# A change to a kernel

A Trainium2 kernel in Tile. Each change is traced through the code before it is run; then its result is given, and at the end why.

## The inputs

From the reference program:

~~~python
D_MODEL = 2048
BATCH = 1
SEQ = 512
DEPTH = 1
H_A = 8
DQK_A = 128
DV_A = 256
D_A = H_A * DV_A
QK_A = H_A * DQK_A
CHUNK = 64
CONV_K = 4
H_B = 16
D_NOPE = 128
D_ROPE = 64
D_HQK = D_NOPE + D_ROPE
D_VB = 128
D_B = H_B * D_VB
Q_LORA = 512
KV_LORA = 512
Q_BLOCK = 128
ROPE_THETA = 10000.0
EPS = 1e-6
NEG_INF = -1e30
SPLIT_SIZES = (QK_A, QK_A, D_A, D_A, H_A, H_A, D_A, Q_LORA, KV_LORA, D_ROPE, D_B, D_MODEL, D_MODEL)
N_IN = sum(SPLIT_SIZES)
kernel_name = "hybrid_mlstm_mla_gated_block"
_drawn_inputs = setup_inputs
def setup_inputs(seed: int = 0) -> dict:
    key = jax.random.key(seed)
    ks = jax.random.split(key, 16)
    f32 = jnp.float32
    def nrm(k, shape, scale):
        return jax.random.normal(k, shape, f32) * scale
    x = nrm(ks[0], (BATCH, SEQ, D_MODEL), 1.0)
    positions = (jax.random.randint(ks[1], (BATCH, 1), 0, 1024, dtype=jnp.int32)
                 + jnp.arange(SEQ, dtype=jnp.int32)[None, :])
    norm_g = 1.0 + nrm(ks[2], (DEPTH, D_MODEL), 0.02)
    w_in = nrm(ks[3], (DEPTH, D_MODEL, N_IN), D_MODEL ** -0.5)
    kb1, kb2 = jax.random.split(ks[4])
    gate_bias = jnp.concatenate([nrm(kb1, (DEPTH, H_A), 0.1),
                                 jnp.linspace(3.0, 6.0, H_A, dtype=f32)[None, :] + nrm(kb2, (DEPTH, H_A), 0.1)], axis=-1)
    conv_w = nrm(ks[5], (DEPTH, CONV_K, 2 * QK_A), CONV_K ** -0.5)
    mlstm_norm_g = 1.0 + nrm(ks[6], (DEPTH, D_A), 0.02)
    w_a = nrm(ks[7], (DEPTH, D_A, D_MODEL), D_A ** -0.5)
    q_lat_g = 1.0 + nrm(ks[8], (DEPTH, Q_LORA), 0.02)
    kv_lat_g = 1.0 + nrm(ks[9], (DEPTH, KV_LORA), 0.02)
    w_uq = nrm(ks[10], (DEPTH, Q_LORA, H_B * D_HQK), Q_LORA ** -0.5)
    w_ukv = nrm(ks[11], (DEPTH, KV_LORA, H_B * (D_NOPE + D_VB)), KV_LORA ** -0.5)
    q_norm_g = 1.0 + nrm(ks[12], (DEPTH, D_HQK), 0.02)
    k_norm_g = 1.0 + nrm(ks[13], (DEPTH, D_HQK), 0.02)
    w_b = nrm(ks[14], (DEPTH, D_B, D_MODEL), D_B ** -0.5)
    w_out = nrm(ks[15], (DEPTH, D_MODEL, D_MODEL), D_MODEL ** -0.5)
    return {"x": x, "positions": positions, "norm_g": norm_g, "w_in": w_in, "gate_bias": gate_bias,
            "conv_w": conv_w, "mlstm_norm_g": mlstm_norm_g, "w_a": w_a, "q_lat_g": q_lat_g,
            "kv_lat_g": kv_lat_g, "w_uq": w_uq, "w_ukv": w_ukv, "q_norm_g": q_norm_g,
            "k_norm_g": k_norm_g, "w_b": w_b, "w_out": w_out}
def setup_inputs(seed=0):
    import zlib
    import numpy as np
    out = dict(_drawn_inputs(seed))
    spreads = {}
    factors = {'norm_g': 7.557,
     'mlstm_norm_g': 8.0,
     'q_lat_g': 8.0,
     'kv_lat_g': 8.0,
     'q_norm_g': 8.0,
     'k_norm_g': 8.0}
    for name, (base, spread) in spreads.items():
        noise = np.random.default_rng([zlib.crc32(name.encode()), seed]).standard_normal(out[name].shape)
        drawn = base * np.exp(spread * noise) if base else spread * noise
        out[name] = __import__('jax').numpy.asarray(drawn.astype(out[name].dtype))
    for name, factor in factors.items():
        out[name] = (out[name] * factor).astype(out[name].dtype)
    return out
~~~

## The kernel

This version passes the check below. Parts that the changes do not touch are left out, as marked.

~~~python
import math
from contextlib import ExitStack
from itertools import chain, islice
import numpy as np
import concourse.bass as bass
import concourse.tile as tile
from concourse import mybir
from concourse._compat import with_exitstack
F32 = mybir.dt.float32
F32R = mybir.dt.float32r
BF16 = mybir.dt.bfloat16
I32 = mybir.dt.int32
AF = mybir.ActivationFunctionType
ALU = mybir.AluOpType
AX = mybir.AxisListType
P = 128
S = 512
T = S // P
D = 2048
KD = D // P
EPS = 1e-6
MASKED = -1e30
H_A, DK_A, DV_A = 8, 128, 256
H_B, DN, DR, DVB = 16, 128, 64, 128
DHQ = DN + DR
LORA = 512
KL = LORA // P
OFF_QA, OFF_KA, OFF_VA, OFF_OA, OFF_IF, OFF_ZA = 0, 1024, 2048, 4096, 6144, 6160
OFF_C, OFF_ZB, OFF_GA, OFF_GB = 8208, 9296, 11344, 13392
NB_RAW, NB_W, NB_L, NB_A, NB_B, NB_HEAD, NB_T, NB_ACC, NB_AUX = 4, 3, 2, 15, 12, 17, 6, 5, 3
NB_X, NB_RING, NB_HI, NB_LO = 5, 8, 3, 2
KEYS_AHEAD, ATTN_STEP, LAST_STEP, MLSTM_STEP, OUT_AHEAD, G_AHEAD = 8000, 8830, (6570, 3500), 3400, 6000, 6
EARLY = {"lat", "c", "gz", "vh", "vl", "rope", "rk"}
# ... lines 34 to 41 left out
):
    nc = tc.nc
    V, A, G, PE, SP = nc.vector, nc.scalar, nc.gpsimd, nc.tensor, nc.sync
    cst = ctx.enter_context(tc.tile_pool(name="cst", bufs=1))
    sp = ctx.enter_context(tc.tile_pool(name="sp", bufs=4))
    tp = ctx.enter_context(tc.tile_pool(name="tp", bufs=NB_T))
    pa = ctx.enter_context(tc.tile_pool(name="pa", bufs=NB_ACC, space=bass.MemoryType.PSUM))
    pb = ctx.enter_context(tc.tile_pool(name="pb", bufs=NB_AUX, space=bass.MemoryType.PSUM))
    dp = ctx.enter_context(tc.tile_pool(name="dp", bufs=1, space=bass.MemoryType.DRAM))
    cst.tile([P, 168], F32, tag="pad", name="pad")
    pools = {}
    def open_pool(name, side="left"):
        guard = tc.tile_pool(name=name, bufs=1, side=side, reuse_waits="tile")
        pools[name] = (guard, guard.__enter__())
        return pools[name][1]
    def close_pool(name):
        pools.pop(name)[0].__exit__(None, None, None)
    uid = [0]
    def nm(s):
        uid[0] += 1
        return f"{s}_{uid[0]}"
    def const(shape, dt, name):
        return cst.tile(shape, dt, tag=name, name=name)
    big_pool = []
    def big(shape, dt, name):
        p, n = big_pool[name in EARLY and len(big_pool) > 1]
        return p.tile(shape, dt, tag="big", name=nm(name), bufs=n)
    def tmp(n, name, dt=F32):
        return tp.tile([P, 516], dt, tag="tmp", name=nm(name))[:, :n]
    def small(shape, name, bufs=None):
        return sp.tile(shape, F32, tag=name, name=nm(name), bufs=bufs)
    def acc():
        return pa.tile([P, 512], F32, tag="acc", name=nm("acc"))
    def aux():
        return pb.tile([P, 512], F32, tag="aux", name=nm("aux"))
    def f32(ap):
        return ap.bitcast(F32)
    def split(dst_hi, dst_lo, src):
        hi = A.copy(dst_hi, src)
        lo = V.tensor_tensor(dst_lo, src, f32(dst_hi), ALU.subtract)
        return hi, lo
    def split_scaled(dst_hi, dst_lo, src, scale):
        A.activation(dst_hi, src, AF.Copy, scale=scale)
        V.scalar_tensor_tensor(dst_lo, src, scale, f32(dst_hi), ALU.mult, ALU.subtract)
    def mm3(ps, lh, ll, rh, rl, start, stop):
        PE.matmul(ps, lh, rh, start=start, stop=False)
        PE.matmul(ps, lh, rl, start=False, stop=False)
        PE.matmul(ps, ll, rh, start=False, stop=stop)
    def rsqrt(dst, a, n):
        y = small([P, n], "rs_y")
        t = small([P, n], "rs_t")
        G.tensor_tensor(y, a, mhalf[:, :n], ALU.pow)
        G.tensor_tensor(t, a, y, ALU.mult)
        G.tensor_tensor(t, t, y, ALU.mult)
        G.tensor_scalar(t, t, -0.5, 1.5, ALU.mult, ALU.add)
        G.tensor_tensor(dst, t, y, ALU.mult)
# ... lines 98 to 101 left out
    def behind_parts(stack):
        for i in marks:
            stack.enter_context(tc.issue_after(i.ins))
    def behind_weights(both=False):
        stack = ExitStack()
        for i in (low[0], high[0]) if both else low:
            stack.enter_context(tc.issue_after(i.ins))
        return stack
    def load_w(src, col, width, kn, first=0):
        per = max(1, 512 // width)
        hi = lo = None
        for i in range(kn):
            k = (i + first) % kn
            if k % per == 0:
                wp = wpool[0]
                raw = wp.tile([P, per, width], F32, tag="raw", name=nm("raw"), bufs=NB_RAW)
                loads[0] = SP.dma_start(
                    raw,
                    src[k * P:(k + per) * P, col:col + width].rearrange("(r p) c -> p r c", p=P),
                )
                hi = wp.tile([P, per, width], F32R, tag="whi", name=nm("whi"), bufs=NB_W)
                lo = wp.tile([P, per, width], F32R, tag="wlo", name=nm("wlo"), bufs=NB_L)
                with ExitStack() as held:
                    if hold[0]:
                        hold[0] -= 1
                        behind_parts(held)
                    high[0], low[0] = split(hi, lo, raw)
            yield hi[:, k % per, :], lo[:, k % per, :]
    later = []
    def run_later():
        if later:
            later.pop(0)()
    def proj_tok(weights, width, lhs, kn, evac):
        ps = [acc() for _ in range(T)]
        for k, (wh, wl) in enumerate(weights):
            lh, ll = lhs(k)
            for t in range(T):
                mm3(ps[t][:, :width], lh[:, t * P:(t + 1) * P], ll[:, t * P:(t + 1) * P], wh, wl,
                    k == 0, k == kn - 1)
            run_later()
            if k < kn - 1:
                yield T * 3 * width
        for t in range(T):
            evac(t, ps[t][:, :width])
        yield T * 3 * width
    def proj_ch(weights, nsub, rhs, kn, evac):
        ps = [acc() for _ in range(nsub)]
        for k, (wh, wl) in enumerate(weights):
# ... lines 150 to 158 left out
        yield nsub * 3 * S
    def drain(gen):
        for _ in gen:
            pass
    balance = [0]
    def weave(main, filler):
        for want in main:
            balance[0] += want
            while balance[0] > 0:
                got = next(filler, None)
                if got is None:
                    balance[0] = 0
                    return drain(main)
                balance[0] -= got
# ... lines 173 to 177 left out
    def load_x(k):
        x_in[k] = tmp(512, "xr").rearrange("p (t c) -> p t c", t=T)
        SP.dma_start(x_in[k], x[0, :, k * P:(k + 1) * P].rearrange("(t p) c -> p t c", p=P))
    load_x(0)
    ident = const([P, P], F32, "ident")
# ... lines 183 to 188 left out
    H8 = KD // 2
    hN, a11, sh, sl, whole = {}, [], [], [], {}
    def make_h(k):
        xr = x_in.pop(k)
        ps = aux()
        for t in range(T):
            PE.transpose(ps[:, t * P:(t + 1) * P], xr[:, t, :], ident)
        hi = hp.tile([P, S], F32R, tag=f"hh{k}", name=nm("hh"))
        lo = hp.tile([P, S], F32R, tag=f"hl{k}", name=nm("hl"))
        split_scaled(hi, lo, ps, ng[:, k:k + 1])
        hT[k] = (hi, lo)
        half, j = divmod(k, H8)
        if half == 0:
            whole[j] = sap.tile([P, 2, S], F32, tag=f"sh{j}", name=nm("hn"))
# ... lines 203 to 205 left out
    def get_h(k):
        if k + 2 < KD and k + 2 not in hT:
            load_x(k + 2)
        if k + 1 < KD and k + 1 not in hT:
            make_h(k + 1)
        return hT[k]
# ... lines 212 to 214 left out
    cq_d = [dp.tile([P, 2, 512], F32, tag=f"cq{i}", name=f"cq{i}") for i in range(2)]
    ckv_d = [dp.tile([P, 2, 512], F32, tag=f"ckv{i}", name=f"ckv{i}") for i in range(2)]
    misc = const([P, T, 80], F32, "misc")
    in_turn = mybir.DependencyInfo(mybir.DependencyClass.NoSync, mybir.DependencyReason.DATA)
    copies = []
# ... lines 220 to 235 left out
    def load_c(col, gates):
        wp, n = wpool[0], 352 if gates else 368
        for k in range(KD):
            raw = wp.tile([P, 384], F32, tag="raw", name=nm("raw"), bufs=NB_RAW - 1)
            loads[0] = SP.dma_start(raw[:, :n], w_in[k * P:(k + 1) * P, col:col + n])
            hi = wp.tile([P, 384], F32R, tag="whi", name=nm("whi"), bufs=NB_W)
            lo = wp.tile([P, 384], F32R, tag="wlo", name=nm("wlo"), bufs=NB_L)
            split(hi[:, :n], lo[:, :n], raw[:, :n])
            if gates:
                split(hi[:, 352:368], lo[:, 352:368], wg_raw[:, k, :])
            yield hi[:, :368], lo[:, :368]
# ... lines 247 to 257 left out
    def spread_r():
        ps = aux()
        for t in range(T):
            dg = tmp(P, "diag")
            V.tensor_scalar(dg, ident, r[:, t:t + 1], None, ALU.mult)
            PE.matmul(ps[:, t * P:(t + 1) * P], ones, dg, start=True, stop=True)
        A.copy(rB, ps)
    htop_d = [dp.tile([P, 2, S], F32, tag=f"ht{k}", name=f"ht{k}") for k in range(H8)]
    def build(j):
        f = whole[j]
        sums, spills = [], []
        def normal():
            V.tensor_tensor(f, f, rB.unsqueeze(1).broadcast_to([P, 2, S]), ALU.mult)
        def parts():
            a = sap.tile([P, 2, 256], F32R, tag=f"a11_{j}", name=nm("a11"))
            b = tmp(512, "a21", F32R).rearrange("p (a c) -> p a c", a=2)
            for dst, n in ((a, 0), (b, 256)):
                split(dst[:, 0, :], dst[:, 1, :], f[:, 0, n:n + 256])
                spills.append((htop_d[j][:, :, n:n + 256], f32(dst)))
            hi = h8p.tile([P, S], F32R, tag=f"h8h{j}", name=nm("h8h"))
            lo = h8p.tile([P, S], F32R, tag=f"h8l{j}", name=nm("h8l"))
            split(hi, lo, f[:, 1, :])
            a11.append(a)
            hN[H8 + j] = (hi, lo)
        def combine():
            a, b = tmp(512, "s12"), tmp(512, "s34")
            s1, s2, s3, s4 = a[:, 0:256], a[:, 256:512], b[:, 0:256], b[:, 256:512]
            V.tensor_tensor(s1, f[:, 0, 256:512], f[:, 1, 256:512], ALU.add)
            V.tensor_tensor(s3, f[:, 0, 0:256], f[:, 0, 256:512], ALU.subtract)
            V.tensor_tensor(s2, s1, f[:, 0, 0:256], ALU.subtract)
            V.tensor_tensor(s4, f[:, 1, 0:256], s2, ALU.subtract)
            sums.extend((a, b))
        def split_sums():
            for spill in spills:
                SP.dma_start(*spill)
            hi = sap.tile([P, 4, 256], F32R, tag=f"sh{j}", name=nm("sh"))
            lo = sap.tile([P, 4, 256], F32R, tag=f"sl{j}", name=nm("sl"))
            for n, src in enumerate(sums):
                src = src.rearrange("p (a c) -> p a c", a=2)
                split(hi[:, 2 * n:2 * n + 2, :], lo[:, 2 * n:2 * n + 2, :], src)
            sh.append(hi)
            sl.append(lo)
# ... lines 300 to 331 left out
    for _ in proj_tok(load_c(OFF_C + 368, False), 368, get_h, KD, evac_c(1)):
# ... lines 333 to 338 left out
    def latent(i, src, gain):
        c = [big([P, 2, 512], F32, "c") for _ in range(2)]
        for n in range(2):
            SP.dma_start(c[n], src[n])
        yield
        for k in range(KL):
            ps = aux()
            for t in range(T):
                PE.transpose(ps[:, t * P:(t + 1) * P], c[t // 2][:, t % 2, k * P:(k + 1) * P], ident)
            lt = big([P, 2, S], F32R, "lat")
            split_scaled(lt[:, 0, :], lt[:, 1, :], ps, gain[:, k:k + 1])
            latT[i].append((lt[:, 0, :], lt[:, 1, :]))
            yield 2000
# ... lines 352 to 354 left out
    v_d = [[dp.tile([P, T, 512], F32, tag=f"v{n}{i}", name=f"v{n}{i}") for n in "hl"] for i in range(4)]
    o_d, z_d, ga_g, gb_g = [
        [dp.tile([P, T, 512], F32, tag=f"{n}{i}", name=f"{n}{i}") for i in range(4)] for n in ("od", "zd", "gga", "ggb")]
    def tanh_out(dst):
        def done(t, src, inner):
            o = src if inner else tmp(512, "ot")
            A.activation(o, src, AF.Tanh, scale=0.5)
            A.dma_start(dst[:, t, :], o)
        return done
    def silu_out(dst):
        def done(t, src, inner):
            o = tmp(512, "ot")
            A.activation(o, src, AF.Tanh, scale=0.5)
            V.scalar_tensor_tensor(o, o, 1.0, src, ALU.add, ALU.mult)
            A.dma_start(dst[:, t, :], o)
        return done
    def silu_out_ch(dst):
        def done(t, src, inner):
            o = tmp(512, "ot")
            A.activation(o, src, AF.Tanh, scale=0.5)
            V.scalar_tensor_tensor(o, o, 1.0, src, ALU.add, ALU.mult)
            n = (t // 2) * 256
            A.dma_start(dst[t % 2][:, :, n:n + 256], o.rearrange("p (s c) -> p s c", s=2))
        return done
    def split_out(dst):
        def done(t, src, inner):
            hi, lo = tmp(512, "oh", F32R), tmp(512, "ol", F32R)
            split(hi, lo, src)
            A.dma_start(dst[0][:, t, :], f32(hi))
            A.dma_start(dst[1][:, t, :], f32(lo))
        return done
    def strassen(jobs, comb):
        count = [0]
        def load(src, row, col, ring):
            if ring:
                q = count[0] % NB_RING
                count[0] += 1
                raw = st["rra" if q < NB_RING - 1 else "rrb"].tile([P, 2, 512], F32, tag=f"rr{q}", name=nm("rr"))
            else:
                raw = st["rx"].tile([P, 2, 512], F32, tag="rx", name=nm("rx"), bufs=NB_X)
            SP.dma_start(raw, src[row:row + 256, col:col + 512].rearrange("(r p) c -> p r c", p=P))
            return raw
        half = H8 * P
        def prep(c, p, j):
            src, col = c["src"], c["col"]
            x, ring = c["x"], c["ring"]
            row = j * 256
            def minus(dst, a, b):
                V.tensor_tensor(dst, a, b, ALU.subtract)
            if p == 0:
                x[j] = load(src, row, col, False)
            elif p == 1:
                ring[0, j] = load(src, row, col + 512, True)
                minus(x[j], ring[0, j], x[j])
            elif p == 2:
                ring[1, j] = load(src, half + row, col + 512, True)
                minus(x[j], ring[1, j], x[j])
            elif p == 4:
                minus(ring[1, j], ring[1, j], ring[0, j])
            elif p == 5:
                ring[2, j] = load(src, half + row, col, True)
            elif p == 6:
                minus(x[j], x[j], ring[2, j])
        def part(c, p, j):
            w = c["ring"][1 if p in (3, 4) else 2, j] if p in (3, 4, 5) else c["x"][j]
            hi = st["wh"].tile([P, 2, 512], F32R, tag="sthi", name=nm("wh"), bufs=NB_HI)
            lo = st["wl"].tile([P, 2, 512], F32R, tag="stlo", name=nm("wl"), bufs=NB_LO)
            marks[:] = split(hi, lo, w)
            c["w"] = c.get("w", []) + [(hi, lo)]
        def mult(c, p, j):
            ps = c["ps"]
            if j == 0:
                if p == 0:
                    ps["a"] = [acc(), acc()]
                elif p == 1:
                    ps["c"] = [acc(), acc()]
                elif p in (2, 6):
                    ps["b"] = [aux(), aux()]
                elif p == 4:
                    ps["d"] = [acc(), aux()]
            out = ps["acbcdab"[p]]
            hi, lo = c["w"].pop(0)
            for n in range(2):
                k = 2 * j + n
                lh, ll = comb(p, k)
                for i in range(4 if c["ch"] else 0):
                    o, ch = out[i // 2][:, (i % 2) * 256:(i % 2 + 1) * 256], slice(i * P, (i + 1) * P)
                    first = k == 0 and p not in (3, 5) and i % 2 == 0
                    PE.matmul(o, hi[:, n, ch], lh, start=first, stop=False, skip_group_check=True)
                    PE.matmul(o, hi[:, n, ch], ll, start=False, stop=False, skip_group_check=True)
                    PE.matmul(o, lo[:, n, ch], lh, start=False, stop=k == H8 - 1, skip_group_check=True)
                for i in range(0 if c["ch"] else 2):
                    tok = slice(i * P, (i + 1) * P)
                    first = k == 0 and p not in (3, 5)
                    cont = p in (3, 5)
                    PE.matmul(out[i], lh[:, tok], hi[:, n, :], start=first, stop=False, skip_group_check=cont)
                    PE.matmul(out[i], lh[:, tok], lo[:, n, :], start=False, stop=False, skip_group_check=cont)
                    PE.matmul(out[i], ll[:, tok], hi[:, n, :], start=False, stop=k == H8 - 1, skip_group_check=cont)
        def finish(c, p):
            ps, outs = c["ps"], c["outs"]
            def keep(name, src):
                c[name] = st["s15"].tile([P, 2, 512], F32, tag=name, name=nm(name))
                later.extend(lambda i=i: A.copy(c[name][:, i, :], src[i]) for i in range(2))
            def summed(i, t, n, a, b, op):
                o = tmp(512, "co")
                V.tensor_tensor(o, a, b, op)
                outs[n](t, o, True)
            if p == 0:
                keep("s1", ps["a"])
            elif p == 1:
                keep("s5", ps["c"])
            elif p in (2, 4):
                u, src = c["s1"], ps["b" if p == 2 else "d"]
                later.extend(lambda i=i: V.tensor_tensor(u[:, i, :], src[i], u[:, i, :], ALU.add) for i in range(2))
                if p == 4:
                    later.extend(lambda i=i: summed(i, 2 + i, 1, c["s5"][:, i, :], u[:, i, :], ALU.add) for i in range(2))
            elif p == 3:
                later.extend(lambda i=i: summed(i, i, 1, ps["c"][i], c["s1"][:, i, :], ALU.add) for i in range(2))
            elif p == 5:
                later.extend(lambda i=i: outs[0](i, ps["a"][i], False) for i in range(2))
            else:
                later.extend(lambda i=i: summed(i, 2 + i, 0, c["s1"][:, i, :], ps["b"][i], ALU.subtract) for i in range(2))
        steps = []
        for src, col, outs, ch in jobs:
            c = dict(src=src, col=col, outs=outs, ch=ch, x={}, ring={}, ps={})
            steps += [(c, p, j) for p in range(7) for j in range(H8 // 2)]
        prep(*steps[0])
        prep(*steps[1])
        part(*steps[0])
        for i in copies:
            tc.add_manual_dep(i.ins, marks[0].ins.name, in_turn, reason="first weights before the copies")
        for n, s in enumerate(steps):
            if n + 2 < len(steps):
                prep(*steps[n + 2])
            if n + 1 < len(steps):
                part(*steps[n + 1])
            mult(*s)
            run_later()
            if s[2] == H8 // 2 - 1:
                finish(s[0], s[1])
            yield 12 * 512
    def comb_h(p, k):
        while len(a11 if p == 0 else sh) <= k:
            run_later()
        if p == 0:
            return a11[k][:, 0, :], a11[k][:, 1, :]
        if p in (5, 6):
            n = slice((p - 5) * 256, (p - 4) * 256)
            return tuple(x[:, n] for x in hN[H8 + k])
        n = {1: 0, 2: 1, 3: 3, 4: 2}[p]
        return sh[k][:, n, :], sl[k][:, n, :]
    STP = ("rra", "rx", "wl", "wh", "rrb", "s15")
    st = {n: open_pool(n, "right") for n in STP}
    jobs = []
    gz_d = [dp.tile([P, 2, S], F32, tag=f"gz{p}", name=f"gz{p}") for p in range(8)]
    gz_pairs = [gz_d[2 * i:2 * i + 2] for i in range(4)]
    for off, dst, kind in ((OFF_OA, o_d, tanh_out), (OFF_ZA, z_d, silu_out), (OFF_GA, ga_g, tanh_out),
                           (OFF_GB, gb_g, tanh_out), (OFF_ZB, gz_pairs, silu_out_ch), (OFF_VA, v_d, split_out)):
        for i in range(2):
            jobs.append((w_in, off + 1024 * i, [kind(dst[2 * i]), kind(dst[2 * i + 1])], off == OFF_ZB))
    pos_f = const([P, T], F32, "pos_f")
    rq = const([P, 2, T, DR], F32, "rq")
    rqa, rqb = rq[:, 0], rq[:, 1]
    ssr = const([P, T], F32, "ssr")
    krope = const([P, T, DR], F32, "krope")
    def rope_setup():
# ... lines 521 to 528 left out
        MAGIC = 12582912.0
        V.tensor_scalar(jq, angf, float(np.float32(2.0 / math.pi)), MAGIC, ALU.mult, ALU.add)
        yield
        V.tensor_scalar(jq, jq, -MAGIC, None, ALU.add)
        rest = math.pi / 2
        parts = []
        for _ in range(4):
            m, e = math.frexp(rest)
            part = math.floor(m * 64) / 64 * 2.0 ** e
            parts.append(part)
            rest -= part
        parts.append(rest)
        for part in parts:
            V.scalar_tensor_tensor(angf, jq, -part, angf, ALU.mult, ALU.add)
            yield
        V.tensor_tensor(z2, angf, angf, ALU.mult)
        yield
        SC = [2.7557319e-06, -1.9841270e-04, 8.3333333e-03, -1.6666667e-01]
        CC = [-2.7557319e-07, 2.4801587e-05, -1.3888889e-03, 4.1666667e-02, -0.5]
# ... lines 548 to 587 left out
        def rope_tables(g, tab):
            ta, tb = tab[:, 0], tab[:, 1]
            g1 = g[:, 0:32].unsqueeze(1).broadcast_to([P, T, 32])
            g2 = g[:, 32:64].unsqueeze(1).broadcast_to([P, T, 32])
            G.tensor_tensor(ta[:, :, 0:32], cos_t, g1, ALU.mult)
            G.tensor_tensor(ta[:, :, 32:64], cos_t, g2, ALU.mult)
            V.scalar_tensor_tensor(tb[:, :, 0:32], sin_t, -1.0, g2, ALU.mult, ALU.mult)
            G.tensor_tensor(tb[:, :, 32:64], sin_t, g1, ALU.mult)
            return ta, tb
# ... lines 597 to 614 left out
    def normalised(src):
        def piece(t):
            x = tmp(512, "lx")
            SP.dma_start(x, src[t // 2][:, t % 2, :])
            return x
        ss = small([P, T], "ssl")
        for t in range(T):
            x = piece(t)
            yield
            yield
            A.activation(junk, x, AF.Square, accum_out=ss[:, t:t + 1])
        G.tensor_scalar(ss, ss, 1.0 / LORA, None, ALU.mult)
        ms = small([P, T], "msl")
        G.tensor_scalar(ms, msx, EPS, None, ALU.mult)
        G.tensor_tensor(ms, ms, ss, ALU.add)
        sc = small([P, T], "scl")
        rsqrt(sc, ms, T)
        for _ in range(4):
            yield
        for t in range(T):
            x = piece(t)
            yield
            yield
            V.tensor_scalar(x, x, sc[:, t:t + 1], None, ALU.mult)
            yield
            SP.dma_start(src[t // 2][:, t % 2, :], x)
    side = chain(rope_setup(), normalised(cq_d), normalised(ckv_d))
    lats = [latent(i, src, gain) for i, (src, gain) in enumerate(((cq_d, qlg), (ckv_d, kvlg)))]
    last = 28 * len(jobs) - 9
    for n, _ in enumerate(strassen(jobs, comb_h)):
        if n == last:
            close_pool("sap")
            wpool[0] = open_pool("wp")
            big_pool.extend((None, (open_pool("bpa"), NB_A)))
            for lat in lats:
                next(lat)
        elif n >= 28:
            with ExitStack() as held:
                behind_parts(held)
                next(side, None)
    assert next(side, None) is None
    hold[0] = 3
    while later:
        run_later()
    for n in reversed(STP):
        close_pool(n)
    big_pool[0] = (open_pool("bpb"), NB_B)
    htp = open_pool("htp", "right")
    for k in range(H8):
        ht = htp.tile([P, 2, S], F32R, tag=f"ht{k}", name=nm("ht"))
        SP.dma_start(f32(ht), htop_d[k])
        hN[k] = (ht[:, 0, :], ht[:, 1, :])
    def load_h(col):
        return load_w(w_in, col, 256, KD, first=H8)
    def get_n(k):
        return hN[(k + H8) % KD]
    gb_d = [dp.tile([P, 2, S], F32, tag=f"gb{p}", name=f"gb{p}") for p in range(8)]
    ga_d = [dp.tile([P, 2, S], F32, tag=f"ga{p}", name=f"ga{p}") for p in range(8)]
    def pair_proj(p, c):
        c["gz"] = big([P, 2, S], F32, "gz")
        SP.dma_start(c["gz"], gz_d[p])
        qn = big([P, T, 2, DN], F32, "qn")
        qr = tmp(512, "qr").rearrange("p (t u f) -> p t u f", t=T, u=2)
        ss = small([P, 2, T, 2], "ss")
        def evac_q(t, ps):
            pv = ps.rearrange("p (u f) -> p u f", u=2)
            A.copy(qn[:, t], pv[:, :, 0:DN])
            V.tensor_copy(qr[:, t], pv[:, :, DN:DHQ])
            for u in range(2):
                A.activation(junk[:, :DHQ], pv[:, u, :], AF.Square, accum_out=ss[:, 0, t, u:u + 1])
# ... lines 685 to 688 left out
        def evac_kv(t, ps):
            pv = ps.rearrange("p (u w f) -> p u w f", u=2, w=2)
            V.tensor_copy(kn[:, t], pv[:, :, 0, :])
            split(vh[:, t], vl[:, t], pv[:, :, 1, :])
            for u in range(2):
                A.activation(junk[:, :DN], pv[:, u, 0, :], AF.Square, accum_out=ss[:, 1, t, u:u + 1])
# ... lines 695 to 704 left out
        def ub(tab):
            return tab.unsqueeze(2).broadcast_to([P, T, 2, tab.shape[-1]])
# ... lines 707 to 714 left out
    qk_d = [dp.tile([P, 2, S], F32, tag=f"qk{h}", name=f"qk{h}") for h in range(H_A)]
    def block_qk(n):
        p, odd = divmod(n, 2)
        def evac(s, ps):
            x = tmp(512, "xq")
            A.copy(x, ps)
            A.dma_start(qk_d[2 * p + s][:, odd, :], x)
        yield from proj_ch(load_h((OFF_KA if odd else OFF_QA) + p * 256), 2, get_n, KD, evac)
    def halves(u):
        return slice(u * 64, u * 64 + 64), slice(64 - u * 64, 128 - u * 64)
    def rope_operands(c):
        ps = {}
# ... lines 727 to 731 left out
        hi = c["krh"] = big([P, 2, S], F32R, "krh")
        lo = c["krl"] = big([P, 2, S], F32R, "krl")
# ... lines 734 to 739 left out
    def transposed(src, scale, name):
        ps = aux()
        for t in range(T):
            PE.transpose(ps[:, t * P:(t + 1) * P], src(t), ident)
        o = big([P, 2, S], F32R, name)
        if scale is None:
            split(o[:, 0, :], o[:, 1, :], ps)
        else:
            split_scaled(o[:, 0, :], o[:, 1, :], ps, scale)
        return o
# ... lines 750 to 754 left out
        ps = aux()
# ... lines 756 to 778 left out
        ps = aux()
# ... lines 780 to 790 left out
        po = aux()
# ... lines 792 to 836 left out
        A.activation(e, e, AF.Exp, scale=-1.0)
# ... lines 838 to 854 left out
        ps = aux()
# ... lines 856 to 863 left out
        ps = aux()
# ... lines 865 to 869 left out
        ps = aux()
# ... lines 871 to 882 left out
    def reload(src, pool, dst, limit):
        g = []
        def fetch():
            p, n = divmod(len(g), 2)
            g.append(pool.tile([P, 2, S], F32R, tag="g", name=nm("g"), bufs=16))
            SP.dma_start(f32(g[-1][:, 1, :]), src[p][:, n, :])
        for _ in range(G_AHEAD):
            fetch()
        yield
        for k in range(KD):
            while len(g) < min(k + 1 + G_AHEAD, limit[0]):
                fetch()
            with behind_weights(True):
                split(g[k][:, 0, :], g[k][:, 1, :], f32(g[k][:, 1, :]))
            dst.append((g[k][:, 0, :], g[k][:, 1, :]))
            yield
    def lazily(g, rest):
        def get(k):
            while k + 1 >= len(g) and len(g) < KD:
                next(rest)
            return g[k]
        return get
    u_t = []
    def out_b(d):
        def evac(t, ps):
            u = u_t[d]
            V.scalar_tensor_tensor(u[:, t, :], u[:, t, :], 1.0, ps, ALU.add, ALU.mult)
        for k, want in enumerate(proj_tok(load_w(w_b, d * 512, 512, KD), 512, get_gb, KD, evac)):
            if k == (13 if d == 0 else 8):
                u_t.append(pools["up"][1].tile([P, T, 512], F32, tag=f"u{d}", name=f"u{d}"))
                SP.dma_start(u_t[d], gb_g[d])
            yield want
    def head_conv(h, c):
        xs, parts = [], []
# ... lines 917 to 924 left out
            def taps(j0, j1):
                for j in range(j0, j1):
                    V.scalar_tensor_tensor(b, xp[:, j:j + S], cw[:, k, j:j + 1], b, ALU.mult, ALU.add)
# ... lines 928 to 958 left out
    balance[0] = 0
    def ahead(only_begun=False):
        while blocks and (begun or not only_begun):
            begun[:] = [True]
            for want in blocks[0]:
                yield want
            del blocks[0], begun[:]
# ... lines 966 to 973 left out
    gp = open_pool("gp", "right")
    gB, ready = [], [12]
    rest = reload(gb_d, gp, gB, ready)
# ... lines 977 to 986 left out
    def with_start():
        for n, want in enumerate(islice(filler, 7)):
            if n < 5:
                next(start)
            yield want
# ... lines 992 to 1035 left out
    def head_mlstm(h, c):
        qT, kT, vh, vl = (c[n] for n in ("qT", "kT", "vh", "vl"))
        pt_a = [big([P, 2, S], F32R, "sta") for _ in range(2)]
        pt_b = big([P, 2, 2, 256], F32R, "stb")
        def dst(j):
            if j < 2:
                return c["wd"][j], pt_a[0][:, j, j * P:], pt_a[1][:, j, j * P:]
            o = (j - 2) * P
            return c["wd"][j], pt_b[:, 0, j - 2, o:], pt_b[:, 1, j - 2, o:]
# ... lines 1045 to 1076 left out
    def head_scale(h, c):
        num, rs, og = (c[n] for n in ("num", "rs", "og"))
        with behind_weights():
            for t in range(T):
                V.scalar_tensor_tensor(og[:, t, :], num[:, t, 0:256], rs[:, t:t + 1], og[:, t, :], ALU.mult, ALU.mult)
    def head_out(h, c):
        for s in range(2):
            ps = aux()
            for t in range(T):
                PE.transpose(ps[:, t * P:(t + 1) * P], c["og"][:, t, s * P:(s + 1) * P], ident)
            go = tmp(512, "go")
            A.activation(go, ps, AF.Copy, scale=mgh[:, 2 * h + s:2 * h + s + 1])
            SP.dma_start(ga_d[h][:, s, :], go)
        hs[h] = None
    def heads():
        conv = begin_conv(1)
        for h in range(H_A):
# ... lines 1094 to 1096 left out
            for n, want in enumerate(head_mlstm(h, hs[h])):
# ... lines 1098 to 1108 left out
                yield want
            drain(ahead)
        for _ in range(2):
            yield OUT_AHEAD
        head_scale(H_A - 1, hs[H_A - 1])
        for _ in range(2):
            yield OUT_AHEAD
        head_out(H_A - 1, hs[H_A - 1])
    def begin_conv(h):
        if h >= H_A:
            return iter(())
        conv = head_conv(h, hs[h])
        next(conv)
        return conv
    balance[0] = 0
    masks = head_masks(0, hs[0])
    for n, load in enumerate(head_load(0, hs[0])):
        next(start, None)
        if n > 2:
            next(masks, None)
        next(filler)
    for _ in range(3):
        next(filler)
    weave(heads(), filler)
    close_pool("bph")
    g2p = open_pool("g2p")
    drain(filler)
    gA = []
    get_ga = lazily(gA, reload(ga_d, g2p, gA, [KD]))
    yT = {}
    def transpose_y(k):
        ps = aux()
        for t in range(T):
            PE.transpose(ps[:, t * P:(t + 1) * P], u_t[k // 4][:, t, (k % 4) * P:(k % 4 + 1) * P], ident)
        y = gp.tile([P, 2, S], F32R, tag="g", name=nm("y"), bufs=16)
        split(y[:, 0, :], y[:, 1, :], ps)
        yT[k] = (y[:, 0, :], y[:, 1, :])
    for d in range(4):
        th = []
        def evac_a(t, ps, th=th, u=u_t[d]):
            th = th[0]
            V.scalar_tensor_tensor(th[:, t, :], th[:, t, :], 1.0, ps, ALU.add, ALU.mult)
            V.tensor_tensor(u[:, t, :], u[:, t, :], th[:, t, :], ALU.add)
        for k, _ in enumerate(proj_tok(load_w(w_a, d * 512, 512, KD), 512, get_ga, KD, evac_a)):
            if k == 8:
                th.append(g2p.tile([P, T, 512], F32, tag="gate", name=nm("gate"), bufs=1))
                SP.dma_start(th[0], ga_g[d])
        later.extend(lambda k=k: transpose_y(k) for k in range(4 * d, 4 * d + 4))
    def get_y(k):
        while k not in yT:
            run_later()
        return yT[k]
    for c0, width in ((0, 512), (512, 512), (1024, 512), (1536, 256), (1792, 256)):
        nb = slice(c0, c0 + width)
        def evac_out(t, ps, nb=nb):
            xo = tmp(nb.stop - nb.start, "xo")
            SP.dma_start(xo, x[0, t * P:(t + 1) * P, nb])
            V.scalar_tensor_tensor(xo, ps, 0.25, xo, ALU.mult, ALU.add)
            SP.dma_start(out[0, t * P:(t + 1) * P, nb], xo)
        drain(proj_tok(load_w(w_out, c0, width, KD), width, get_y, KD, evac_out))
    for name in ("g2p", "wp", "up", "gp"):
        close_pool(name)
_INS = ["x", "positions", "norm_g", "w_in", "gate_bias", "conv_w", "mlstm_norm_g", "w_a",
        "q_lat_g", "kv_lat_g", "w_uq", "w_ukv", "q_norm_g", "k_norm_g", "w_b", "w_out"]
_STACKED = {"w_in", "w_a", "w_uq", "w_ukv", "w_b", "w_out"}
def _constants():
    theta = np.float32(-math.log(10000.0)) * np.arange(0, DR, 2, dtype=np.float32) / np.float32(DR)
    freq = np.exp(theta.astype(np.float64)).astype(np.float32)
    i = np.arange(P)
    return {
        "ident_c": np.eye(P, dtype=np.float32),
        "tri_c": (i[:, None] <= i[None, :]).astype(np.float32),
        "mask_c": np.where(i[None, :] <= i[:, None], 0.0, MASKED).astype(np.float32),
        "freq_c": freq[None, :],
    }
def kernel(**inputs):
    import concourse.bacc as _bacc
    from concourse.bass_utils import run_bass_kernel_spmd as _run
    nc = _bacc.Bacc("TRN2", target_bir_lowering=False, num_devices=1, dynamic_dma_scratch_size=1024)
    arrays, args = {}, []
    for name in _INS:
# ... lines 1190 to 1194 left out
    for name, a in arrays.items():
        args.append(nc.dram_tensor(name, a.shape, mybir.dt.from_np(a.dtype), kind="ExternalInput").ap())
    args.append(nc.dram_tensor("out_0", (1, S, D), F32, kind="ExternalOutput").ap())
# ... lines 1198 to 1202 left out
~~~

## The check

Each version is built for the chip and then run in the instruction-level simulator with its race detector on. The run must end, and the outputs must be finite and agree with the reference within bounds. A version can fail by a data race, a semaphore race, a deadlock, NaN or inf, wrong values, a read of memory that it has not written, or a refusal by the build. The simulator fills memory that was never written with NaN and refuses most reads of bytes that still belong to an earlier tile. Tile gives a tile its slot at its first write; tiles of one tag take their slots in the order in which the code first writes them, while other ready work may be reordered; a deadlock over slots is found when the kernel is built.

## Change 1, to the kernel above

~~~diff
--- before.py
+++ after.py
@@ -383,22 +383,17 @@
             A.dma_start(dst[0][:, t, :], f32(hi))
             A.dma_start(dst[1][:, t, :], f32(lo))
         return done
-    def strassen(jobs, comb):
+    def strassen(jobs, comb, place, rows, nj):
         count = [0]
         def load(src, row, col, ring):
-            if ring:
-                q = count[0] % NB_RING
-                count[0] += 1
-                raw = st["rra" if q < NB_RING - 1 else "rrb"].tile([P, 2, 512], F32, tag=f"rr{q}", name=nm("rr"))
-            else:
-                raw = st["rx"].tile([P, 2, 512], F32, tag="rx", name=nm("rx"), bufs=NB_X)
+            count[0] += ring
+            raw = place("rr" if ring else "rx", count[0])
             SP.dma_start(raw, src[row:row + 256, col:col + 512].rearrange("(r p) c -> p r c", p=P))
             return raw
-        half = H8 * P
         def prep(c, p, j):
             src, col = c["src"], c["col"]
             x, ring = c["x"], c["ring"]
-            row = j * 256
+            row, row2 = rows(j)
             def minus(dst, a, b):
                 V.tensor_tensor(dst, a, b, ALU.subtract)
             if p == 0:
@@ -407,31 +402,24 @@
                 ring[0, j] = load(src, row, col + 512, True)
                 minus(x[j], ring[0, j], x[j])
             elif p == 2:
-                ring[1, j] = load(src, half + row, col + 512, True)
+                ring[1, j] = load(src, row2, col + 512, True)
                 minus(x[j], ring[1, j], x[j])
             elif p == 4:
                 minus(ring[1, j], ring[1, j], ring[0, j])
             elif p == 5:
-                ring[2, j] = load(src, half + row, col, True)
+                ring[2, j] = load(src, row2, col, True)
             elif p == 6:
                 minus(x[j], x[j], ring[2, j])
         def part(c, p, j):
             w = c["ring"][1 if p in (3, 4) else 2, j] if p in (3, 4, 5) else c["x"][j]
-            hi = st["wh"].tile([P, 2, 512], F32R, tag="sthi", name=nm("wh"), bufs=NB_HI)
-            lo = st["wl"].tile([P, 2, 512], F32R, tag="stlo", name=nm("wl"), bufs=NB_LO)
+            hi, lo = place("wh", 0), place("wl", 0)
             marks[:] = split(hi, lo, w)
             c["w"] = c.get("w", []) + [(hi, lo)]
         def mult(c, p, j):
             ps = c["ps"]
             if j == 0:
-                if p == 0:
-                    ps["a"] = [acc(), acc()]
-                elif p == 1:
-                    ps["c"] = [acc(), acc()]
-                elif p in (2, 6):
-                    ps["b"] = [aux(), aux()]
-                elif p == 4:
-                    ps["d"] = [acc(), aux()]
+                if p in (0, 1, 2, 4, 6):
+                    ps["acbcdab"[p]] = [bank() for bank in c["banks"]["acbcdab"[p]]]
             out = ps["acbcdab"[p]]
             hi, lo = c["w"].pop(0)
             for n in range(2):
@@ -442,18 +430,18 @@
                     first = k == 0 and p not in (3, 5) and i % 2 == 0
                     PE.matmul(o, hi[:, n, ch], lh, start=first, stop=False, skip_group_check=True)
                     PE.matmul(o, hi[:, n, ch], ll, start=False, stop=False, skip_group_check=True)
-                    PE.matmul(o, lo[:, n, ch], lh, start=False, stop=k == H8 - 1, skip_group_check=True)
+                    PE.matmul(o, lo[:, n, ch], lh, start=False, stop=k == 2 * nj - 1, skip_group_check=True)
                 for i in range(0 if c["ch"] else 2):
                     tok = slice(i * P, (i + 1) * P)
                     first = k == 0 and p not in (3, 5)
                     cont = p in (3, 5)
                     PE.matmul(out[i], lh[:, tok], hi[:, n, :], start=first, stop=False, skip_group_check=cont)
                     PE.matmul(out[i], lh[:, tok], lo[:, n, :], start=False, stop=False, skip_group_check=cont)
-                    PE.matmul(out[i], ll[:, tok], hi[:, n, :], start=False, stop=k == H8 - 1, skip_group_check=cont)
+                    PE.matmul(out[i], ll[:, tok], hi[:, n, :], start=False, stop=k == 2 * nj - 1, skip_group_check=cont)
         def finish(c, p):
             ps, outs = c["ps"], c["outs"]
             def keep(name, src):
-                c[name] = st["s15"].tile([P, 2, 512], F32, tag=name, name=nm(name))
+                c[name] = place(name, 0)
                 later.extend(lambda i=i: A.copy(c[name][:, i, :], src[i]) for i in range(2))
             def summed(i, t, n, a, b, op):
                 o = tmp(512, "co")
@@ -475,14 +463,15 @@
             else:
                 later.extend(lambda i=i: summed(i, 2 + i, 0, c["s1"][:, i, :], ps["b"][i], ALU.subtract) for i in range(2))
         steps = []
-        for src, col, outs, ch in jobs:
-            c = dict(src=src, col=col, outs=outs, ch=ch, x={}, ring={}, ps={})
-            steps += [(c, p, j) for p in range(7) for j in range(H8 // 2)]
+        for src, col, outs, ch, banks in jobs:
+            c = dict(src=src, col=col, outs=outs, ch=ch, banks=banks, x={}, ring={}, ps={})
+            steps += [(c, p, j) for p in range(7) for j in range(nj)]
         prep(*steps[0])
         prep(*steps[1])
         part(*steps[0])
         for i in copies:
             tc.add_manual_dep(i.ins, marks[0].ins.name, in_turn, reason="first weights before the copies")
+        copies.clear()
         for n, s in enumerate(steps):
             if n + 2 < len(steps):
                 prep(*steps[n + 2])
@@ -490,7 +479,9 @@
                 part(*steps[n + 1])
             mult(*s)
             run_later()
-            if s[2] == H8 // 2 - 1:
+            if nj < 4:
+                run_later()
+            if s[2] == nj - 1:
                 finish(s[0], s[1])
             yield 12 * 512
     def comb_h(p, k):
@@ -503,6 +494,16 @@
             return tuple(x[:, n] for x in hN[H8 + k])
         n = {1: 0, 2: 1, 3: 3, 4: 2}[p]
         return sh[k][:, n, :], sl[k][:, n, :]
+    BANKS = {"a": (acc, acc), "b": (aux, aux), "c": (acc, acc), "d": (acc, aux)}
+    def place_in(kind, n):
+        if kind == "rr":
+            q = (n - 1) % NB_RING
+            return st["rra" if q < NB_RING - 1 else "rrb"].tile([P, 2, 512], F32, tag=f"rr{q}", name=nm("rr"))
+        pool, dt, n = {"rx": ("rx", F32, NB_X), "wh": ("wh", F32R, NB_HI), "wl": ("wl", F32R, NB_LO)}.get(
+            kind, ("s15", F32, 1))
+        return st[pool].tile([P, 2, 512], dt, tag=kind, name=nm(kind), bufs=n)
+    def rows_in(j):
+        return j * 256, H8 * P + j * 256
     STP = ("rra", "rx", "wl", "wh", "rrb", "s15")
     st = {n: open_pool(n, "right") for n in STP}
     jobs = []
@@ -511,7 +512,7 @@
     for off, dst, kind in ((OFF_OA, o_d, tanh_out), (OFF_ZA, z_d, silu_out), (OFF_GA, ga_g, tanh_out),
                            (OFF_GB, gb_g, tanh_out), (OFF_ZB, gz_pairs, silu_out_ch), (OFF_VA, v_d, split_out)):
         for i in range(2):
-            jobs.append((w_in, off + 1024 * i, [kind(dst[2 * i]), kind(dst[2 * i + 1])], off == OFF_ZB))
+            jobs.append((w_in, off + 1024 * i, [kind(dst[2 * i]), kind(dst[2 * i + 1])], off == OFF_ZB, BANKS))
     pos_f = const([P, T], F32, "pos_f")
     rq = const([P, 2, T, DR], F32, "rq")
     rqa, rqb = rq[:, 0], rq[:, 1]
@@ -641,7 +642,7 @@
     side = chain(rope_setup(), normalised(cq_d), normalised(ckv_d))
     lats = [latent(i, src, gain) for i, (src, gain) in enumerate(((cq_d, qlg), (ckv_d, kvlg)))]
     last = 28 * len(jobs) - 9
-    for n, _ in enumerate(strassen(jobs, comb_h)):
+    for n, _ in enumerate(strassen(jobs, comb_h, place_in, rows_in, H8 // 2)):
         if n == last:
             close_pool("sap")
             wpool[0] = open_pool("wp")
@@ -1135,14 +1136,64 @@
     drain(filler)
     gA = []
     get_ga = lazily(gA, reload(ga_d, g2p, gA, [KD]))
-    yT = {}
+    yT, first_half = {}, {}
+    y_tiles = []
+    def turned(d, n):
+        ps = aux()
+        for t in range(T):
+            PE.transpose(ps[:, t * P:(t + 1) * P], u_t[d][:, t, n * P:(n + 1) * P], ident)
+        return ps
     def transpose_y(k):
-        ps = aux()
-        for t in range(T):
-            PE.transpose(ps[:, t * P:(t + 1) * P], u_t[k // 4][:, t, (k % 4) * P:(k % 4 + 1) * P], ident)
-        y = gp.tile([P, 2, S], F32R, tag="g", name=nm("y"), bufs=16)
+        ps = turned(*divmod(k, 4))
+        n = k - H8
+        if n < 6:
+            if n % 2 == 0:
+                y_tiles.append(pools["up"][1].tile([P, 2, 2, S], F32R, tag=f"u{n // 2}", name=nm("y")))
+            y = y_tiles[-1][:, n % 2]
+        else:
+            y = gp.tile([P, 2, S], F32R, tag="g", name=nm("y"), bufs=16)
         split(y[:, 0, :], y[:, 1, :], ps)
         yT[k] = (y[:, 0, :], y[:, 1, :])
+    def sums_y(d, n):
+        f, a, b = [], [], []
+        def copies():
+            for m in (n, n + 2):
+                ps = turned(d, m)
+                f.append(tmp(512, "yf"))
+                A.copy(f[-1], ps)
+        def combine():
+            a.append(tmp(512, "s12"))
+            b.append(tmp(512, "s34"))
+            s1, s2, s3, s4 = a[0][:, 0:256], a[0][:, 256:512], b[0][:, 0:256], b[0][:, 256:512]
+            V.tensor_tensor(s1, f[0][:, 256:512], f[1][:, 256:512], ALU.add)
+            V.tensor_tensor(s3, f[0][:, 0:256], f[0][:, 256:512], ALU.subtract)
+            V.tensor_tensor(s2, s1, f[0][:, 0:256], ALU.subtract)
+            V.tensor_tensor(s4, f[1][:, 0:256], s2, ALU.subtract)
+        def parts():
+            if n == 0:
+                first_half[d] = gp.tile([P, 2, 2, 256], F32R, tag="g", name=nm("ya"), bufs=16)
+            one = first_half[d][:, n]
+            two = gp.tile([P, 2, S], F32R, tag="g", name=nm("yb"), bufs=16)
+            split(one[:, 0, :], one[:, 1, :], f[0][:, 0:256])
+            split(two[:, 0, :], two[:, 1, :], f[1])
+            yT[4 * d + n] = [one, two]
+        def part_sums():
+            hi = gp.tile([P, 4, 256], F32R, tag="g", name=nm("yh"), bufs=16)
+            lo = gp.tile([P, 4, 256], F32R, tag="g", name=nm("yl"), bufs=16)
+            for m, src in enumerate((a[0], b[0])):
+                src = src.rearrange("p (a c) -> p a c", a=2)
+                split(hi[:, 2 * m:2 * m + 2, :], lo[:, 2 * m:2 * m + 2, :], src)
+            yT[4 * d + n] += [hi, lo]
+        return copies, combine, parts, part_sums
+    def comb_y(p, k):
+        one, two, hi, lo = yT[k // 2 * 4 + k % 2]
+        if p == 0:
+            return one[:, 0, :], one[:, 1, :]
+        if p in (5, 6):
+            n = slice((p - 5) * 256, (p - 4) * 256)
+            return two[:, 0, n], two[:, 1, n]
+        n = {1: 0, 2: 1, 3: 3, 4: 2}[p]
+        return hi[:, n, :], lo[:, n, :]
     for d in range(4):
         th = []
         def evac_a(t, ps, th=th, u=u_t[d]):
@@ -1153,19 +1204,49 @@
             if k == 8:
                 th.append(g2p.tile([P, T, 512], F32, tag="gate", name=nm("gate"), bufs=1))
                 SP.dma_start(th[0], ga_g[d])
-        later.extend(lambda k=k: transpose_y(k) for k in range(4 * d, 4 * d + 4))
-    def get_y(k):
-        while k not in yT:
+        while later:
             run_later()
-        return yT[k]
+        if d < 2:
+            for n in range(2):
+                later.extend(sums_y(d, n))
+        else:
+            later.extend(lambda k=k: transpose_y(k) for k in range(4 * d, 4 * d + 4))
+    part_d = [dp.tile([P, T, 512], F32, tag=f"part{i}", name=f"part{i}") for i in range(4)]
+    def part_out(dst):
+        def done(t, src, inner):
+            o = src
+            if not inner:
+                o = tmp(512, "ot")
+                A.copy(o, src)
+            A.dma_start(dst[:, t, :], o)
+        return done
+    keeps = []
+    def place_y(kind, n):
+        if kind in ("s1", "s5"):
+            if kind == "s1":
+                keeps.append(g2p.tile([P, T, 512], F32, tag="gate", name=nm("keep"), bufs=1))
+            return keeps[-1][:, 0:2] if kind == "s1" else keeps[-1][:, 2:4]
+        return g2p.tile([P, 2, 512], F32 if kind in ("rr", "rx") else F32R, tag="g", name=nm(kind), bufs=16)
+    banks0 = {"a": (aux, aux), "b": (acc, acc), "c": (acc, acc), "d": (acc, aux)}
+    jobs = [(w_out, 1024 * i, [part_out(part_d[2 * i]), part_out(part_d[2 * i + 1])], False, (banks0, BANKS)[i])
+            for i in range(2)]
+    drain(strassen(jobs, comb_y, place_y, lambda j: (j * 512, j * 512 + 256), 2))
+    while later:
+        run_later()
     for c0, width in ((0, 512), (512, 512), (1024, 512), (1536, 256), (1792, 256)):
         nb = slice(c0, c0 + width)
-        def evac_out(t, ps, nb=nb):
-            xo = tmp(nb.stop - nb.start, "xo")
-            SP.dma_start(xo, x[0, t * P:(t + 1) * P, nb])
-            V.scalar_tensor_tensor(xo, ps, 0.25, xo, ALU.mult, ALU.add)
-            SP.dma_start(out[0, t * P:(t + 1) * P, nb], xo)
-        drain(proj_tok(load_w(w_out, c0, width, KD), width, get_y, KD, evac_out))
+        xo = []
+        def rest(t, nb=nb, xo=xo, width=width):
+            xo.append(tmp(width, "xo"))
+            SP.dma_start(xo[t], x[0, t * P:(t + 1) * P, nb])
+            po = tmp(width, "po")
+            SP.dma_start(po, part_d[nb.start // 512][:, t, nb.start % 512:nb.start % 512 + width])
+            V.scalar_tensor_tensor(xo[t], po, 0.25, xo[t], ALU.mult, ALU.add)
+        def evac_out(t, ps, nb=nb, xo=xo):
+            V.scalar_tensor_tensor(xo[t], ps, 0.25, xo[t], ALU.mult, ALU.add)
+            SP.dma_start(out[0, t * P:(t + 1) * P, nb], xo[t])
+        later.extend([lambda: None] * 2 + [lambda t=t: rest(t) for t in range(4)])
+        drain(proj_tok(load_w(w_out[H8 * P:, :], c0, width, H8), width, lambda k: yT[H8 + k], H8, evac_out))
     for name in ("g2p", "wp", "up", "gp"):
         close_pool(name)
 _INS = ["x", "positions", "norm_g", "w_in", "gate_bias", "conv_w", "mlstm_norm_g", "w_a",
~~~

### Trace

1. The hunks, in order.
   - `strassen` takes `place, rows, nj`. `load` asks `place` for `rr`/`rx` tiles, and `prep` uses `row, row2`.
   - `part` and `keep` ask `place`. `mult` takes PSUM tiles from `c["banks"]`; `stop` is at `2 * nj - 1`.
   - `copies.clear()`, and a second `run_later()` per step if `nj < 4`.
   - `BANKS`, `place_in`, `rows_in` carry the old choices; the first call passes `H8 // 2`.
   - `turned`, `sums_y`, `comb_y` and a new `transpose_y` build y operands in `gp` tag `g`, `up` tags `u0..u2`, `tmp` and `aux`.
   - The w_a loop drains `later` before extending it.
   - A second `strassen` multiplies rows 0..1023 of w_out into DRAM `part_d`, with weights in `g2p` tag `g` and sums in tag `gate`.
   - The last projection covers rows 1024..2047 and adds `part_d`.

2. Is the first call the same? The old ring index was the count before its increment; now `count[0] += ring` comes first and `place_in` uses `(n - 1) % NB_RING`, giving 0, 1, .. 7, 0. `rows_in` gives `j*256` and `1024 + j*256`. `s1`/`s5` take the default `("s15", F32, 1)`. With nj = 4, `k == 7` stops, and no second `run_later` runs. Same behaviour.

3. Operand algebra. `sums_y(d, n)` transposes blocks n and n+2 of u_t[d]: f[0] is block 4d+n, f[1] is 4d+n+2, tokens in the free dimension. s1..s4 have the formulas of `combine` in `build`. `comb_y` maps k = 0,1,2,3 to keys 0,1,4,5, which `parts` stores for d = 0,1 and n = 0,1. Weights: j=0 loads 0..255 and 256..511, j=1 loads 512..767 and 768..1023; sub-row r=n is block 4j+n and 4j+2+n. They match. The list order `[one, two] + [hi, lo]` matches the unpacking.

4. Are the operands written before use? During d=1's projection 16 `run_later` calls run the 8 closures of d=0; during d=2, those of d=1; during d=3, k=8..11. k=12..15 remain and run two a step at strassen steps 0 and 1. Keys 0,1,4,5 exist before `mult`; 8..15 before the last projection.

5. `gp` tag `g`, 16 slots of 4 KiB: per d one `ya` (2·2·256·4 = 4096 bytes), two each of `yb`, `yh`, `yl`: 7, so 14 for two d. k=14,15 make n=6,7: 2 more. Exactly 16, after the gB tiles' last use in `drain(filler)`. No seventeenth tile asks for a slot.

6. `up` reuse: y tile [P,2,2,512] is 8192 bytes, as [P,T,512] is. k=8,9 go to `u0`, k=10,11 to `u1`; u_t[0] and u_t[1] were last read in the d=1 and d=2 passes. k=12,13 take `u2`: could they overwrite u_t[2] early? Its readers are the transposes of k=8..11, emitted during d=3, before k=12. No cycle: none of those readers needs k=12.

7. In-place weights with nj = 2, where lookahead is tightest. Step numbers: p0 = 0,1, p1 = 2,3, ... p6 = 12,13. n=0: `prep(2)` rewrites x[0], whose `part(0)` was emitted before the loop; then `part(1)` reads x[1]. n=1: `prep(3)` rewrites x[1] after that part. n=6: `prep(8)` rewrites ring[1,0], read by `part(6)` at n=5; `part(7)` reads ring[1,1], rewritten at n=7 by `prep(9)`. n=10: `prep(12)` subtracts ring[2,0], which `part(10)` read at n=9 and nobody rewrites. All readers precede their writers in code, so Tile's dependencies hold the values.

8. Closures, job 0. Steps 0,1 run the four transposes; finish p0 queues s1 copies, run at step 2, before p5 adds to `a` at step 10. s5 copies run at step 4, before p3 adds to `c` at step 6. u += b at step 6; p3's sums at step 8; u += d at step 10, then s5 + u at 11; `a` out at step 12; p6's two at step 14. p6 replaces `ps["b"]` only at step 12, and p2's closure holds the old `src`. Order is right.

9. PSUM slots. pa has 5, pb 3. Job 0: a = 2 aux, the third serves the remaining transposes, freed by each split; c = 2 acc, b = 2 acc, d = fifth acc and third aux at step 8. p6 needs 2 acc at step 12; c was consumed at step 8, b at 6. Job 1: a needs 2 acc at step 14 while only p6's two are held. Its b takes 2 aux, freed by step 12. p6's b at step 26 finds d's aux consumed at step 24. No hold-and-wait. Accumulation: p5 and p3 add without `start` in the same tiles whose bits p0 and p1 set; the Trainium skill's PSUM page says a matmul adds where the bit is set and engine reads leave it.

10. `g2p` tag `g`: x 2, ring at most 4 to 6, parts a few pairs, next job's x 2: below 16. The first loads wait for gA tiles released through d=3's k loop, whose matmuls do not need them. `gate`: keep takes the slot after d=3's `th` is read; job 1's s1 is first written after step 15, after job 0's last reads at step 14. s5 is the other half `[:, 2:4]` of the same tile.

11. `tmp`, 6 slots. `sums_y` holds 4. The last loop: k=2..5 run `rest(0..3)`, each with xo and po; the four xo live to `evac_out`. Order xo0 po0 xo1 po1 xo2 po2 fills six; could xo3 stall forever? po0 ends at `V.scalar_tensor_tensor(xo[t], po, ...)`, which needs no later tile, so a slot returns to the free pool, and po3 gets po1's. The next width's xo come after stores that wait for nothing later. Closes.

12. `part_d` coverage: outs[0] gets t=0,1 at p5 and 2,3 at p6; outs[1] t=0,1 at p3 and 2,3 at p4. Reads use part start//512 and start%512: 1536 gives part 3 at 0, 1792 part 3 at 256. All written, by tracked DRAM tiles. The result is x + 0.25·po + 0.25·ps. Six closures fit in 8 trips, so `xo` is full at evac.

13. Legality and names. Copies out of PSUM run on ScalarE and splits on ScalarE and VectorE; matmul operands are F32R as before; VectorE takes two PSUM inputs nowhere (u and s5 are SBUF). Rebinding `rest` and `jobs` comes after their printed uses; `copies` inside `sums_y` is local; `copies.clear()` keeps a late dependency from pointing back. `proj_tok` is printed, and left-out lines carry no changed code.

14. Weighing. The pool footprints do not grow, rows, keys and banks agree, and Strassen rounding over half the sum resembles what w_in already uses; its exact effect against the bound is the small numeric risk. The riskiest access is xo/po with four tiles held across six slots, closed by po's last read in `rest`. A pass is forecast.

Verdict before the run: it passes the check (chance of passing: 86 in 100).

### Result

The version passed the check. It also gave the right result on a Trainium2 chip.

## Why change 1 passed

A near version deadlocked:

~~~text
DeadlockException: Deadlock detected!
Tile acc_312_1629 (needed by I-1633, InstMatmult from kernel.py::438) is waiting for a slot of tag 'acc' of pool 'pa' (bufs=5); all of that tag's slots are held by acc_216_1118, acc_217_1119, acc_218_1120, acc_219_1121, acc_311_1628.
Tile wl_319_1655 (needed by I-1657, InstTensorTensor from kernel.py::81) is waiting for a slot of tag 'wl' of pool 'wl' (bufs=2); all of that tag's slots are held by wl_307_1619, wl_310_1625.
Tile wh_323_1679 (needed by I-1681, InstTensorCopy from kernel.py::80) is waiting for a slot of tag 'wh' of pool 'wh' (bufs=3); all of that tag's slots are held by wh_306_1618, wh_309_1624, wh_318_1654.
[cut]
~~~

From that version to this one:

~~~diff
--- before.py
+++ after.py
@@ -472,4 +472,5 @@
         for i in copies:
             tc.add_manual_dep(i.ins, marks[0].ins.name, in_turn, reason="first weights before the copies")
+        copies.clear()
         for n, s in enumerate(steps):
             if n + 2 < len(steps):
~~~

`strassen` runs twice, and both calls walk `for i in copies:` with `tc.add_manual_dep(i.ins, marks[0].ins.name, in_turn, reason="first weights before the copies")`. In the first call that holds the listed copies behind that call's first weight split. Without `copies.clear()` the second call would tie the same early copies to the first split of the w_out weights, traced far later. Those weights take `g2p` slots that the w_a products free, and those products need `acc` slots asked for after the first call's, so a cycle forms. With the list emptied, the second call adds no edge.

The near version differs only in that line. Its message shows the first call stalled: pools `wh` (bufs=3) and `wl` (bufs=2) match `NB_HI` and `NB_LO`, which only `place_in` uses; the second call takes its weights from `g2p`. The waiting `acc_312_1629` is likely the second tile of `"a": (acc, acc)`, with `acc_311_1628` the first. Four older tiles, `acc_216_1118` to `acc_219_1121`, fill the other slots: as many as `[acc() for _ in range(T)]` takes, so likely the last projection's, unread because their copies wait. The lines that fill `copies` are left out. The rule is in the code and the message: an edge must not make an early slot holder wait for work queued behind that slot.

The trace in hindsight. The forecast was right. Step 13 closed the deciding line in a clause: `copies.clear()` "keeps a late dependency from pointing back"; the near version's deadlock confirms it, though step 14 ranked the xo/po tiles as riskier. Recounted: 14 plus 2 tiles in the 16 `g` slots; 4 xo and 4 po over `NB_T` = 6, with po slots returning; sums consumed at steps 6, 8, 10, 11, 12 and 14. The pass settles the slot doubts of steps 9 to 11 for the build, and the check settles the rounding that step 14 left as a guess; the chip run gave the right result too. Step 13's clause rested partly on the left-out lines that fill `copies`.

To carry over. When a function that adds manual dependencies from a shared list is called a second time, check that the list is emptied or refilled, so that early instructions holding slots are not made to wait for the later call's work.
